# A change to a kernel

A Trainium2 kernel in raw Bass. Each change is traced through the code before it is run; then its result is given, and at the end why.

## The inputs

From the reference program:

~~~python
D_MODEL = 1024
BATCH = 1
SEQ = 1024
DEPTH = 1
DEC_BATCH = 1
DEC_SEQ = 32
PAST_LEN = 256
CHUNK = 64
MEM_LEN = 256
HG_HEADS = 4
HG_DIM = 128
HG_WIDTH = HG_HEADS * HG_DIM
FX_HEADS = 8
FX_DIM = 64
FX_WIDTH = FX_HEADS * FX_DIM
MIX_WIDTH = HG_WIDTH + FX_WIDTH
IN_COLS = 4 * HG_WIDTH + 3 * FX_WIDTH + FX_HEADS
Q_BLOCK = 128
XA_HEADS = 4
XA_DIM = D_MODEL // XA_HEADS
N_GROUPS = 4
EXPERTS_PER_GROUP = 8
N_EXPERTS = N_GROUPS * EXPERTS_PER_GROUP
TOP_K = 2
D_EXPERT = 512
ROW_BLOCK = 128
LN_EPS = 1e-5
RMS_EPS = 1e-6
DN_ALPHA = (2 * DEPTH) ** 0.25
DN_BETA = (8 * DEPTH) ** -0.25
kernel_name = 'hymba_style_hgrn2_fox_hmoe_stream_step'
F32 = jnp.float32
~~~

The reference program's inputs, by name, type and shape:

~~~text
x_prompt: float32 [1, 1024, 1024]
x_sample: float32 [1, 32, 1024]
cache_fox_k: float32 [1, 1, 256, 8, 64]
cache_fox_v: float32 [1, 1, 256, 8, 64]
cache_fox_logf: float32 [1, 1, 256, 8]
state_hgrn: float32 [1, 1, 4, 128, 128]
cache_mem_k: float32 [1, 1, 256, 4, 256]
cache_mem_v: float32 [1, 1, 256, 4, 256]
mem_prompt: float32 [1, 256, 1024]
w_in: float32 [1, 1024, 3592]
fox_fbias: float32 [1, 8]
hgrn_lb: float32 [2, 512]
hgrn_norm_g: float32 [1, 512]
w_out: float32 [1, 1024, 1024]
ln1_g: float32 [1, 1024]
ln1_b: float32 [1, 1024]
xa_wq: float32 [1, 1024, 1024]
xa_wk: float32 [1, 1024, 1024]
xa_wv: float32 [1, 1024, 1024]
xa_wo: float32 [1, 1024, 1024]
ln2_g: float32 [1, 1024]
ln2_b: float32 [1, 1024]
moe_w_group: float32 [1, 1024, 4]
moe_b_group: float32 [1, 4]
moe_w_expert: float32 [1, 1024, 32]
moe_b_expert: float32 [1, 32]
moe_w_gate: float32 [1, 32, 1024, 512]
moe_w_up: float32 [1, 32, 1024, 512]
moe_w_down: float32 [1, 32, 512, 1024]
ln3_g: float32 [1, 1024]
ln3_b: float32 [1, 1024]
~~~

## The kernel

This version passes the check below. Parts that the changes do not touch are left out, as marked.

~~~python
import numpy as np
import concourse.bass as bass
from concourse import mybir
from contextlib import ExitStack
F32 = mybir.dt.float32
I32 = mybir.dt.int32
U32 = mybir.dt.uint32
ALU = mybir.AluOpType
ACT = mybir.ActivationFunctionType
AX = mybir.AxisListType
P = 128
D = 1024
KD = D // P
SEQ, DEC = 1024, 32
T = SEQ + DEC
NT = (T + P - 1) // P
PAST, MEM = 256, 256
HH, HD = 4, 128
FH, FD = 8, 64
XH, XD = 4, 256
G, EG = 4, 8
NE = G * EG
DE = 512
KE = DE // P
C = 96
NS = C // 32
NOVER = (2 * T) // C
NB = NE + NOVER
ALPHA = 2.0 ** 0.25
LN_EPS, RMS_EPS = 1e-5, 1e-6
BANK = 512
BIG = 1.0e30
FAR = 65536.0
KX = FD + 2
ROUND = 1.5 * 2.0 ** 23
CLAMP = 80.0
THIRD = T // 3
TQ = T // 4
C_HG, C_FX = HH * HD, FH * FD
def rows_of(t):
    return P if t < NT - 1 else DEC
def cols_of(t):
    return slice(t * P, t * P + rows_of(t))
def build(nc, io):
    ctx = ExitStack()
    with ctx:
        def sem(name):
            return ctx.enter_context(nc.semaphore(name))
        NCONST = 2000
        consts = ctx.enter_context(nc.sbuf_tensor("consts", [P, NCONST], F32))
        cpos = [0]
        def const(n):
            a = cpos[0]
            cpos[0] += n
            assert cpos[0] <= NCONST, cpos[0]
            return consts[:, a:a + n]
# ... lines 57 to 60 left out
        before = const(P)
# ... lines 62 to 92 left out
        gate2 = const(2 * NS).rearrange("p (b a) -> p b a", a=NS)
# ... lines 94 to 96 left out
        ARENA = 51200
        arena = ctx.enter_context(nc.sbuf_tensor("arena", [P, ARENA], F32))
        XT, W, MIX = 0, KD * T, KD * T + 8192
        R = MIX + KD * T
        def at(a, n):
            assert a + n <= ARENA, (a, n)
            return arena[:, a:a + n]
        def view(_at, names, **n):
            size = 1
            for v in n.values():
                size *= v
            return at(_at, size).rearrange(f"p ({names}) -> p {names}", **n)
# ... lines 109 to 141 left out
        Q_IN, K_IN, Q_ALL, MIDDLE, K_END = range(5)
# ... lines 143 to 158 left out
        EXP = [0, 12288, 24576]
        gu = [view(a, "m k n", m=2, k=KD, n=DE) for a in EXP]
        wd = [view(a + 8192, "k n", k=KE, n=D) for a in EXP]
        xe = view(R + 11776, "a s n", a=2, s=NS, n=256)
        xeT = view(R + 13312, "a s k t", a=3, s=NS, k=KD, t=32)
        hh = view(R + 15616, "s n", s=NS, n=P)
        hhT = view(R + 16000, "a s k t", a=3, s=NS, k=KE, t=32)
        ye = [view(R + 17152 + 768 * a, "s n", s=NS, n=256) for a in range(3)]
        sg = view(R + 19456, "s n", s=NS, n=P)
        ln3_par = view(R + 23552, "i n", i=2, n=D)
        Y_TURNS = [(NE + 2 - i) // 3 for i in range(3)]
        rt = [R + 23552]
        def route(names, **n):
            size = 1
            for v in n.values():
                size *= v
            rt[0] += size
            return view(rt[0] - size, names, **n)
# ... lines 177 to 182 left out
        earlier = route("t n", t=NT + 1, n=NE)
        y_row = route("n a", n=NE, a=NS)
        rt[0] = R + 21504
        gl = route("t n", t=NT, n=G)
        gsel = route("t n", t=NT, n=G)
        big = [route("t n", t=NT, n=NE) for _ in range(4)]
        products = view(rt[0] - 3 * NT * NE, "k n", k=2 * NT, n=NE)
        chosen = route("k t n", k=2, t=NT, n=NE)
        first, second = chosen[:, 0], chosen[:, 1]
        vals = route("i t", i=18, t=NT)
        assert rt[0] <= R + 23552
        rt[0] = R + 19968
        overs = route("i e", i=4, e=NE)
        over3 = route("j e", j=NOVER, e=NE)
        gates = route("n a", n=NB, a=NS)
        tokq = route("n a", n=NB, a=NS)
        none_q = route("n a", n=NB, a=NS)
        assert rt[0] <= R + 21504
        rt[0] = R + 13312
        pick = route("k t r", k=2, t=NT, r=C)
        place = route("k t n", k=2, t=NT, n=2 * NB)
        assert rt[0] <= R + 17408
        g1 = view(0, "t n", t=NT, n=D)
        g2 = view(NT * D, "t n", t=NT, n=D)
        scrap = at(R + 9216, D)
        TAIL = [NT - 1] + list(range(NT - 1))
        psum = ctx.enter_context(nc.psum_tensor("psum", [P, 8 * BANK], F32))
        x2_dram = nc.dram_tensor("x2_rows", [T, D], F32, kind="Internal").ap()
        y_dram = nc.dram_tensor("y_blocks", [NB * C, D], F32, kind="Internal").ap()
# ... lines 212 to 247 left out
        places_ready, row_ready = sem("places_ready"), sem("row_ready")
# ... lines 249 to 254 left out
        g_exp, xt_ready, h_ready, y_ready = (sem(n) for n in ("g_exp", "xt_ready", "h_ready", "y_ready"))
        gate_ready = sem("gate_ready")
        o_w, o_down, o_x = ([sem(f"{n}{i}") for i in range(2)] for n in ("o_w", "o_down", "o_x"))
        o_xt, o_gu, o_h, o_dn, o_y = (sem(n) for n in ("o_xt", "o_gu", "o_h", "o_dn", "o_y"))
        places_stored = sem("places_stored")
        o_gate, o_out = sem("o_gate"), sem("o_out")
# ... lines 261 to 263 left out
        def banked(ps):
            return ps.rearrange("p (b n) -> p b n", n=BANK)[:, :, 0:THIRD]
        def thirds(x):
            return x.rearrange("p (b n) -> p b n", n=THIRD)
        jobs, bank_last, taken = {}, {}, {"act": 0, "dve": 0, "gate": 0, "exp": 0}
        def free_banks(pe, key, banks, consumer):
            need = {}
            for b in banks:
                if b in bank_last:
                    _, _, c, n = jobs[bank_last[b]]
                    need[c] = max(need.get(c, 0), n + 1)
            for c, n in need.items():
                pe.wait_ge(evac[c], n)
            if consumer is not None:
                enter_job(key, banks, consumer)
            return psum[:, banks[0] * BANK:(banks[-1] + 1) * BANK]
        def enter_job(key, banks, consumer):
            assert key not in jobs
            jobs[key] = (len(jobs) + 1, banks, consumer, taken[consumer])
            taken[consumer] += 1
            for b in banks:
                bank_last[b] = key
        def filled(eng, key):
            n, banks, _, _ = jobs[key]
            eng.wait_ge(pe_done, n)
            return psum[:, banks[0] * BANK:(banks[-1] + 1) * BANK]
        def wait_count(eng, s, n):
            if not (isinstance(n, int) and n == 0):
                eng.wait_ge(s, n)
        def emptied(eng, key):
            _, _, c, n = jobs[key]
            eng.wait_ge(evac[c], n + 1)
        used = {"act": 0, "dve": 0, "gate": 0, "exp": 0}
        def take(ins, key):
            _, _, c, n = jobs[key]
            assert used[c] == n, (key, used[c], n)
            used[c] += 1
            ins.then_inc(evac[c], 1)
        def chain_of(eng, s):
            n = [0]
            def link(ins):
                n[0] += 1
                ins.then_inc(s, 1)
                eng.wait_ge(s, n[0])
            return link
# ... lines 309 to 311 left out
        def halves(w):
            v = w.rearrange("(k p) n -> p k n", p=P)
            return v[:, 0:4, :], v[:, 4:8, :]
        def colhalf(w, s):
            return w.rearrange("(p k) n -> p k n", k=KD)[:, :, s * 512:(s + 1) * 512]
        W_ORDER = ["fk", "fq", "fv", "zi", "zf", "zq", "zg", "wo1", "wo0", "wk0", "wk1", "wv0", "wv1",
                   "wq0", "wq1", "xo1", "xo0"]
        W_LAST = {"fk": ("FK", NT - 1), "fq": ("FQ", 3), "fv": ("FV", NT - 2), "zf": ("ZF", 3, 2), "zq": ("ZQ", 3, 2),
# ... lines 320 to 322 left out
        def slot_of(name):
            return W_ORDER.index(name) % 2
        def weights(eng, name):
            n = W_ORDER.index(name)
            eng.wait_ge(w_loaded[n % 2], 16 * (n // 2 + 1))
            return wslot[n % 2]
        assert slot_of("wo0") == 0 and slot_of("xo0") == 0
        FOX = [([0, 1, NT - 1, 2, 3], 3, [[0], [1], [2]], 2),
               ([4, 5, 6, 7], 2, [[0, 1], [2, 3]], 2)]
        FOX_FIRST = [0, 5 * FH]
        FV_LATE = [1, NT - 1, 2, 3, 4, 5, 6, 7]
        FV_STEPS = [(0, s) for s in list(range(3 * FH)) + list(range(5 * FH - 4, 5 * FH)) + [5 * FH + 1, 5 * FH + 3]] \
            + [(1, 0), (1, 1)]
        assert FV_LATE[-1] == NT - 2 and len(FV_STEPS) == 4 * len(FV_LATE)
        def key_blocks(i, h):
            if i < NT - 1:
                return [(ka[0:KX, h, j * P:(j + 1) * P], fv[:, j, h * FD:(h + 1) * FD], P) for j in range(i + 1)]
            return [(kac[0:KX, h, j * P:(j + 1) * P], fvc[:, j, h * FD:(h + 1) * FD], P) for j in range(2)] + \
                [(ka[0:KX, h, SEQ:T], fv[0:DEC, NT - 1, h * FD:(h + 1) * FD], DEC)]
        def score_cols(i):
            return (i + 1) * P if i < NT - 1 else PAST + DEC
        HG = [(h, c) for h in range(HH) for c in range(NT)]
        HALVES = [(name, m, c, half) for name, m in
                  [(n, m) for m in range(HH) for n in ("ZF", "ZQ")] + [("ZG", m) for m in range(HH)]
                  for c in range(3) for half in range(2)]
        PER_HEAD = 12
        def hg_step(u):
            steps = [s for s in range(len(HG) + 2) if PER_HEAD + 5 + 4 * s // 3 == u]
            return steps[0] if steps else None
        def hg_head(u, r):
            h = (u - r) // PER_HEAD
            return h if (u - r) % PER_HEAD == 0 and 0 <= h < HH else None
        def third(c):
            return slice(c * THIRD, (c + 1) * THIRD)
        PAIR = [psum[:, 2 * i * BANK:2 * i * BANK + D] for i in range(4)]
        block = ctx.enter_context(nc.Block())
        @block.tensor
        def _(pe):
            mm = nc.tensor.matmul
            def turn(out, a):
                n = a.shape[0]
                return nc.tensor.transpose(out, a, ident[0:n, 0:n])
            def columns(key, banks, consumer, lhs, rhs):
                ps = free_banks(pe, key, banks, consumer)
                for k in range(KD):
                    for c in range(3):
                        last = mm(ps[:, c * BANK:c * BANK + THIRD], lhs(k), rhs[:, k, c * THIRD:(c + 1) * THIRD],
                                  start=(k == 0), stop=(k == KD - 1))
                last.then_inc(pe_done, 1)
            def rows(key, banks, consumer, lhs, rhs, n, width=512):
                ps = free_banks(pe, key, banks, consumer)
                q = width // 4
# ... lines 375 to 385 left out
            def turn_keys(key, banks, src, n, j):
                ps = free_banks(pe, key, banks, "act")
                for h in range(4):
                    last = turn(ps[0:FD, h * P:h * P + n], src[0:n, (4 * j + h) * FD:(4 * j + h + 1) * FD])
                last.then_inc(pe_done, 1)
# ... lines 391 to 531 left out
            def hg_state(h, c):
                return states[:, h % 2, {0: None, NT - 1: 9}.get(c, c), :] if c else None
            def hg_pe(s):
# ... lines 535 to 559 left out
                if 0 <= s - 2 < len(HG):
                    h, c = HG[s - 2]
                    n = rows_of(c)
                    A = hA[h % 2]
# ... lines 564 to 575 left out
            def next_bank():
                ring[0] += 1
                return ring[0] % 4
# ... lines 579 to 598 left out
            def turn_rows(key, banks, consumer, src, n, strided=True):
                ps = free_banks(pe, key, banks, consumer)
                for k in range(KD):
                    a = src[0:n, k:D:KD] if strided else src[0:n, k * P:(k + 1) * P]
                    last = turn(ps[:, k * P:k * P + n], a)
                last.then_inc(pe_done, 1)
# ... lines 605 to 741 left out
            B_U = [psum[:, a * BANK:(a + 2) * BANK] for a in (0, 2, 4)]
            B_Y = psum[:, 6 * BANK:8 * BANK]
            def gate_up(b, by_tile=False):
                for a in range(NS):
                    if by_tile and a < NS - 1:
                        pe.wait_ge(x0_ready, a + 1)
                    if by_tile and a == NS - 1:
                        pe.wait_ge(xt_ready, 1)
                    for k in range(KD):
                        for j in range(4):
                            out = B_U[b][32 * j:32 * j + 32, a * 256:(a + 1) * 256].rearrange("p (m n) -> p m n", m=2)
                            last = mm(out, xeT[:, b, a, k, :], gu[b][:, :, k, j * P:(j + 1) * P],
                                      start=(k == 0), stop=(k == KD - 1))
                return last
            def down(b):
                for a in range(NS):
                    for k in range(KE):
                        for j in range(4):
                            last = mm(B_Y[32 * j:32 * j + 32, a * 256:(a + 1) * 256], hhT[:, b, a, k, :],
                                      wd[b][:, k, j * 256:(j + 1) * 256], start=(k == 0), stop=(k == KE - 1))
                return last
            def step(e, r, turn_n, first=False):
                s, before_s = r % 3, (r - 1) % 3
                if not first:
                    pe.wait_ge(xt_ready, e + 1)
                pe.wait_ge(wg_in[s], 16 * (turn_n + r // 3) + 16)
                pe.wait_ge(wu_in[s], 16 * (turn_n + r // 3) + 16)
                gate_up(s, first).then_inc(gu_done, 1)
                if not first:
                    pe.wait_ge(h_ready, e)
                    pe.wait_ge(wd_in[before_s], 16 * (turn_n + (r - 1) // 3) + 16)
                    if not isinstance(e, int) or e > 1:
                        pe.wait_ge(y_ready, e - 1)
# ... lines 775 to 784 left out
            pe.wait_ge(tables_ready, 1)
            n_over = pe.value_load(over_i[0:1, NOVER:NOVER + 1], min_val=0, max_val=NOVER)
            O_Y = psum[:, 6 * BANK:8 * BANK]
            def spilled(j, b, turn_n):
                pe.wait_ge(o_xt, j + 1)
                pe.wait_ge(o_w[b], 32 * turn_n + 32)
                if isinstance(j, int):
                    pe.wait_ge(y_ready, NE - 1 + j)
                for a in range(NS):
                    for k in range(KD):
                        for q in range(4):
                            out = psum[32 * q:32 * q + 32, (3 * b + a) * BANK:(3 * b + a) * BANK + 256]
                            last = mm(out.rearrange("p (m n) -> p m n", m=2), xeT[:, b, a, k, :],
                                      gu[b][:, :, k, q * P:(q + 1) * P], start=(k == 0), stop=(k == KD - 1))
                    last.then_inc(o_gu, 1)
                pe.wait_ge(o_down[b], 16 * turn_n + 16)
                if isinstance(j, int) and j == 0:
                    pe.wait_ge(y_ready, NE)
                else:
                    pe.wait_ge(o_y, j)
                for a in range(NS):
                    pe.wait_ge(o_h, 3 * j + a + 1)
                    for k in range(KE):
                        for q in range(4):
                            last = mm(O_Y[32 * q:32 * q + 32, a * 256:(a + 1) * 256], hhT[:, b, a, k, :],
                                      wd[b][:, k, q * 256:(q + 1) * 256], start=(k == 0), stop=(k == KE - 1))
                    if a > 0:
                        last.then_inc(o_dn, 1)
            with pe.If(n_over > 0):
                spilled(0, 0, 0)
            with pe.If(n_over > 1):
                spilled(1, 1, 0)
            with pe.If(n_over > 2):
                with pe.Fori(1, NOVER // 2) as i:
                    for b in range(2):
                        with pe.If(2 * i + b < n_over):
# ... lines 821 to 832 left out
        def _(sp):
# ... lines 834 to 856 left out
            def store(dst, src, s=None):
                outs[0] += 16
                sp.dma_start(dst, src).then_inc(out_done, 16)
# ... lines 860 to 893 left out
            def state_load(h):
                sp.dma_start(states[:, h % 2, 9, :], state_src[h]).then_inc(state_in[h % 2], 16)
            def states_out(h):
                emptied(sp, ("DS", h * NT + NT - 1))
                sp.dma_start(io["state_p"][h], states[:, h % 2, 8, :]).then_inc(state_out[h % 2], 16)
                sp.dma_start(io["state_s"][h], states[:, h % 2, 0, :]).then_inc(state_out[h % 2], 16)
# ... lines 900 to 918 left out
            def rows_in(t):
                return io["x_prompt"][0, t * P:(t + 1) * P, :] if t < NT - 1 else io["x_sample"][0]
# ... lines 921 to 944 left out
            def x2_out(t):
                sp.wait_ge(ln_ready, NT + t + 1)
                sp.dma_start(x2_dram[t * P:t * P + rows_of(t), :], x2[0:rows_of(t), t, :]).then_inc(x2_stored, 16)
# ... lines 948 to 967 left out
            def dyn(w, e):
                return w[bass.ds(e, 1)].rearrange("a p k n -> (a p) k n")
            def load_gate_up(e, s):
                sp.wait_ge(gu_done, e - 2)
                sp.dma_start(gu[s][:, 0], dyn(gate_w, e)).then_inc(wg_in[s], 16)
                sp.dma_start(gu[s][:, 1], dyn(up_w, e)).then_inc(wu_in[s], 16)
            def load_down(e, s):
                sp.wait_ge(y_done, e - 2)
                sp.dma_start(wd[s], dyn(down_w, e)).then_inc(wd_in[s], 16)
# ... lines 977 to 984 left out
            sp.wait_ge(tables_ready, 1)
            n_over = sp.value_load(over_i[0:1, NOVER:NOVER + 1], min_val=0, max_val=NOVER)
            def spilled(j, b):
                e = sp.value_load(over_i[0:1, bass.ds(j, 1)], min_val=0, max_val=NE - 1)
                if isinstance(j, int):
                    sp.wait_ge(gu_done, NE - 1 + j)
                else:
                    sp.wait_ge(o_gu, 3 * j - 3)
                sp.dma_start(gu[b][:, 0], dyn(gate_w, e)).then_inc(o_w[b], 16)
                sp.dma_start(gu[b][:, 1], dyn(up_w, e)).then_inc(o_w[b], 16)
                if isinstance(j, int):
                    sp.wait_ge(y_done, NE - 1 + j)
                else:
                    sp.wait_ge(o_dn, 2 * j - 2)
                sp.dma_start(wd[b], dyn(down_w, e)).then_inc(o_down[b], 16)
            with sp.If(n_over > 0):
# ... lines 1001 to 1025 left out
        def _(act):
            A = nc.scalar.activation
            link = chain_of(act, act_chain)
            def copy_job(key, out, src):
                take(A(out, src, ACT.Copy), key)
            def turned_keys(key, dst, col, n, j):
                ps = filled(act, key).rearrange("p (h t) -> p h t", t=P)
                copy_job(key, dst[0:FD, 4 * j:4 * j + 4, col:col + n], ps[0:FD, :, 0:n])
# ... lines 1034 to 1090 left out
            def head_exp(h, piece):
# ... lines 1092 to 1102 left out
                elif piece == 3:
                    act.wait_ge(arg_in_ready, h + 1)
                    if h >= 2:
                        act.wait_ge(ro_ready, h - 1)
                    A(H[:, K_IN, :], H[:, Q_IN, :], ACT.Exp, scale=-1.0).then_inc(exp_done, 1)
                else:
                    A(H[:, Q_IN, :], H[:, Q_IN, :], ACT.Exp).then_inc(exp_done, 1)
            def hg_act(s):
                if s < len(HG):
                    n = rows_of(HG[s][1])
                    copy_job(("KE", s), keT[0:n, s % 3, :], filled(act, ("KE", s))[0:n, 0:P])
                if 0 <= s - 2 < len(HG):
                    h, c = HG[s - 2]
                    n = rows_of(c)
                    copy_job(("HO", s - 2), hq[:, h, c * P:c * P + n], filled(act, ("HO", s - 2))[:, 0:n])
                    if c == NT - 1:
                        act.wait_ge(evac["act"], jobs[("HO", s - 2)][3] + 1)
                        A(hA[h % 2][:, K_IN, :], hq[:, h, :], ACT.Square).then_inc(sq_ready, 1)
            act.wait_ge(fv_out, 32)
            for u, (name, m, c, half) in enumerate(HALVES):
                if half == 1:
# ... lines 1124 to 1130 left out
                    else:
                        if m:
                            act.wait_ge(gated, 3 * (m - 1) + c + 1)
                        A(tmp[:, third(c)], ps, ACT.Exp, scale=-1.0).then_inc(g_exped, 1)
                if hg_step(u) is not None:
                    hg_act(hg_step(u))
# ... lines 1137 to 1148 left out
                if h is not None:
# ... lines 1150 to 1153 left out
                    emptied(act, ("SS", h, 2))
                    A(root, root, ACT.Exp, scale=-0.5).then_inc(rms_ready, 1)
            def ln_scale(u, n):
                act.wait_ge(var_ready, u + 1)
                link(A(lnv[0:n, u % 2:u % 2 + 1], meanvar[0:n, u % 2, 1:2], ACT.Ln, bias=eps_ln[0:n, :]))
                A(rstd[0:n, u % 2:u % 2 + 1], lnv[0:n, u % 2:u % 2 + 1], ACT.Exp, scale=-0.5).then_inc(rstd_ready, 1)
            for i in range(2):
                act.wait_ge(state_out[i], 32 * HH // 2)
# ... lines 1162 to 1203 left out
            act.wait_ge(route_sum, 1)
            A(gl, gl, ACT.Exp).then_inc(route_exped, 1)
            A(vals[:, 4, :], vals[:, 4, :], ACT.Exp).then_inc(route_exped, 1)
            B_Y = psum[:, 6 * BANK:8 * BANK]
            gate_rows = [psum[:, a * BANK:a * BANK + NS * 256].rearrange("p (s m n) -> p s m n", m=2, n=P)[:, :, 0, :]
                         for a in (0, 2, 4)]
            def store_y(rows, slot, s):
                for q in range(4):
                    act.dma_start(rows[:, 256 * q:256 * q + 256].rearrange("(a t) n -> t a n", t=32),
                                  ye[slot][32 * q:32 * q + 32]).then_inc(s, 16)
            def y_rows(e, b, slot, turn_n):
                act.wait_ge(y_done, e + 1)
                act.wait_ge(gate_ready, e + 1)
                wait_count(act, y_out[slot], 16 * NS * turn_n)
                for a in range(NS):
                    last = A(ye[slot][:, a, :], B_Y[:, a * 256:(a + 1) * 256], ACT.Copy, scale=gate2[:, b, a:a + 1])
                last.then_inc(y_ready, 1)
            def act_step(e, r, turn_n):
                act.wait_ge(gu_done, e + 1)
                if not isinstance(e, int) or e > 0:
                    act.wait_ge(h_ready, e)
                A(sg, gate_rows[r % 3], ACT.Exp, scale=-1.0).then_inc(g_exp, 1)
                if not isinstance(e, int) or e > 0:
                    y_rows(e - 1, (r - 1) % 2, (r - 1) % 3, turn_n + (r - 1) // 3)
# ... lines 1228 to 1234 left out
            act.wait_ge(tables_ready, 1)
            n_over = act.value_load(over_i[0:1, NOVER:NOVER + 1], min_val=0, max_val=NOVER)
            O_Y = psum[:, 6 * BANK:8 * BANK]
            def spilled(j, b):
                if isinstance(j, int) and j == 0:
                    act.wait_ge(h_ready, NE)
                else:
                    act.wait_ge(o_h, 3 * j)
                for a in range(NS):
                    act.wait_ge(o_gu, 3 * j + a + 1)
                    A(sg[:, a, :], psum[:, (3 * b + a) * BANK:(3 * b + a) * BANK + P], ACT.Exp, scale=-1.0)\
                        .then_inc(g_exp, 1)
                act.wait_ge(o_gate, j + 1)
                act.wait_ge(o_dn, 2 * j + 1)
                if isinstance(j, int):
                    act.wait_ge(y_out[b], 16 * NS * Y_TURNS[b])
                for a in range(2):
                    A(ye[b][:, a, :], O_Y[:, a * 256:(a + 1) * 256], ACT.Copy, scale=gate2[:, b, a:a + 1])
                act.wait_ge(o_dn, 2 * j + 2)
                A(ye[b][:, 2, :], O_Y[:, 512:768], ACT.Copy, scale=gate2[:, b, 2:3]).then_inc(o_y, 1)
                act.wait_ge(o_y, j + 1)
                store_y(y_dram[bass.ds(j * C + NE * C, C), :], b, o_out)
                act.wait_ge(o_out, 64 * j + 64)
                A(lnv[:, 0:1], eps_ln, ACT.Copy)
            with act.If(n_over > 0):
                spilled(0, 0)
            with act.If(n_over > 1):
                spilled(1, 1)
            with act.If(n_over > 2):
                with act.Fori(1, NOVER // 2) as i:
                    for b in range(2):
                        with act.If(2 * i + b < n_over):
                            spilled(2 * i + b, b)
            for i in range(3):
                act.wait_ge(y_out[i], 16 * NS * Y_TURNS[i])
            A(rstd[:, 1:2], eps_ln, ACT.Copy).then_inc(fin_ready, 1)
            for u, t in enumerate(TAIL):
                n = rows_of(t)
# ... lines 1273 to 1275 left out
                link(A(scrap[0:n, :], y, ACT.Copy, accum_out=total))
                A(neg_mean, total, ACT.Copy, scale=-1.0 / D).then_inc(mean_ready, 1)
                act.wait_ge(mean_ready, u + 1)
                link(A(scrap[0:n, :], y, ACT.Square, bias=neg_mean, accum_out=squares))
                link(A(log_var, squares, ACT.Ln, bias=eps_ln[0:n, :], scale=1.0 / D))
                A(scale, log_var, ACT.Exp, scale=-0.5).then_inc(rstd_ready, 1)
        @block.vector
        def _(dve):
            V = nc.vector
            link = chain_of(dve, dve_chain)
            TS, TT, STT = V.tensor_scalar, V.tensor_tensor, V.scalar_tensor_tensor
            def copy_job(key, out, src):
                take(V.tensor_copy(out, src), key)
            def copy_rows(key, out, n):
                ps = filled(dve, key)
                if n == DEC:
                    for j in range(4):
                        last = V.tensor_copy(out[:, j * P:(j + 1) * P], ps[DEC * j:DEC * j + DEC, 0:P])
                    take(last, key)
                else:
                    copy_job(key, out, ps[0:n, :])
# ... lines 1297 to 1314 left out
            dve.wait_ge(evac["dve"], jobs[("FF",)][3] + 1)
            STT(ffe[0:FH, :], ffz[0:FH, :], -1.0, ffz[0:FH, :], ALU.mult, ALU.min).then_inc(ff_nabs, 1)
            dve.wait_ge(ff_logged, 1)
            STT(fflf[0:FH, :], ffz[0:FH, :], 0.0, ffe[0:FH, :], ALU.min, ALU.subtract).then_inc(logf_ready, 1)
            dve.wait_ge(logf_ready, 1)
            dve.wait_ge(cache_loaded, 16 * 3)
# ... lines 1321 to 1323 left out
            def running(out, src, start):
                keep = one_col[0:FH, :].to_broadcast([FH, src.shape[1]])
                return V.tensor_tensor_scan(out, keep, src, start, ALU.mult, ALU.add)
# ... lines 1327 to 1329 left out
            link(TS(dc[0:FH, :], dc[0:FH, :], -1.0, None, ALU.mult))
            TS(ffe[0:FH, :], ffz[0:FH, :], -1.0, None, ALU.mult).then_inc(decay_ready, 1)
            copy_job(("FV", 0), fv[:, 0, :], filled(dve, ("FV", 0)))
            lf_ps = filled(dve, ("LF",))
# ... lines 1334 to 1382 left out
            def forget_third(h, c):
                f = hk[:, h % 2, third(c)]
                emptied(dve, ("ZF", h, c))
                link(TS(f, f, 1.0, None, ALU.add))
                link(V.reciprocal(f, f))
                last = TS(f, f, lb1[:, h:h + 1], lb[:, h:h + 1], ALU.mult, ALU.add)
                if c == 2:
                    last.then_inc(f_ready, 1)
            def keys_and_sums(h):
                k = hk[:, h % 2, :]
                dve.wait_ge(f_logged, h + 1)
                TS(k, k, -1.0, 1.0, ALU.mult, ALU.add).then_inc(k_ready, 1)
                for c in range(NT):
                    b = hb[:, h % 2, cols_of(c)]
                    last = V.tensor_tensor_scan(b, one_col.to_broadcast([P, rows_of(c)]), b, 0.0, ALU.mult, ALU.add)
                last.then_inc(b_ready, 1)
            def middle_arg(h):
                dve.wait_ge(b_ready, h + 1)
                if h >= 2:
                    dve.wait_ge(pe_done, jobs[("HO", (h - 2) * NT + NT - 1)][0])
                b = hb[:, h % 2, 0:SEQ].rearrange("p (c l) -> p c l", l=P)
                o = hA[h % 2][:, MIDDLE, 0:SEQ].rearrange("p (c l) -> p c l", l=P)
                mid = b[:, :, 63:64].to_broadcast([P, 8, 64])
                TT(o[:, :, 0:64], mid, b[:, :, 0:64], ALU.subtract)
                TT(o[:, :, 64:P], b[:, :, 64:P], mid, ALU.subtract).then_inc(arg_mid_ready, 1)
            def clamp_arg(h):
                dve.wait_ge(arg_in_taken, h + 1)
                a = hA[h % 2][:, Q_IN, :]
                TS(a, a, CLAMP, -CLAMP, ALU.min, ALU.max).then_inc(arg_in_ready, 1)
            def query(h, piece):
                H = hA[h % 2]
                emptied(dve, ("ZQ", h, 2))
                dve.wait_ge(exp_done, 5 * h + (1, 2, 5)[piece])
                if piece == 0:
                    o = H[:, MIDDLE, 0:SEQ].rearrange("p (c l) -> p c l", l=P)[:, :, 64:P]
                    q = hq[:, h, 0:SEQ].rearrange("p (c l) -> p c l", l=P)[:, :, 64:P]
                    TT(o, o, q, ALU.mult)
                elif piece == 1:
                    TT(H[:, Q_ALL, :], H[:, Q_ALL, :], hq[:, h, :], ALU.mult)
                else:
                    TT(H[:, Q_IN, :], H[:, Q_IN, :], hq[:, h, :], ALU.mult).then_inc(hA_dve, 1)
            def read_out(h):
                dve.wait_ge(rms_ready, h + 1)
                TT(hq[:, h, :], hq[:, h, :], hA[h % 2][:, K_IN, :], ALU.mult).then_inc(ro_ready, 1)
                dve.wait_ge(ro_ready, h + 1)
            def gate_third(m, c):
                g = tmp[:, third(c)]
                dve.wait_ge(g_exped, 3 * m + c + 1)
                link(TS(g, g, 1.0, None, ALU.add))
                link(V.reciprocal(g, g))
                ps = filled(dve, ("ZG", m, c))[:, 0:THIRD]
                take(STT(g, ps, gain[:, m:m + 1], g, ALU.mult, ALU.mult), ("ZG", m, c))
                emptied(dve, ("ZG", m, c))
            def gate_head(m, c):
                last = TT(mixT[:, m, third(c)], mixT[:, m, third(c)], tmp[:, third(c)], ALU.mult)
                last.then_inc(gated, 1)
            def hg_dve(s):
# ... lines 1440 to 1448 left out
                if 0 <= s - 1 < len(HG):
                    h, c = HG[s - 1]
                    ps = filled(dve, ("DS", s - 1))
                    S = states[:, h % 2]
# ... lines 1453 to 1499 left out
            def norm(u, t, g, b):
                n = rows_of(t)
                y = x1[0:n, t, :]
                V.bn_stats(stats[0:n, u % 2, 0:6], y[:, 0:512])
                link(V.bn_stats(stats[0:n, u % 2, 6:12], y[:, 512:D]))
                V.bn_aggr(meanvar[0:n, u % 2, :], stats[0:n, u % 2, :]).then_inc(var_ready, 1)
                dve.wait_ge(var_ready, u + 1)
                STT(y, y, meanvar[0:n, u % 2, 0:1], g[0:n, :], ALU.subtract, ALU.mult).then_inc(normed, 1)
                dve.wait_ge(normed, u + 1)
                dve.wait_ge(rstd_ready, u + 1)
                STT(y, y, rstd[0:n, u % 2:u % 2 + 1], b[0:n, :], ALU.mult, ALU.add).then_inc(ln_ready, 1)
            dve.wait_ge(lnp_loaded, 64)
            for t in range(NT):
# ... lines 1513 to 1527 left out
                def up(x, n):
                    return x[:, t].unsqueeze(2).to_broadcast([P, nt, n])
                def along(x, n):
                    return x.unsqueeze(1).to_broadcast([P, nt, n])
# ... lines 1532 to 1567 left out
            for s in range(NT + 4):
                if s < NT:
                    n = rows_of(s)
                    ps = filled(dve, ("XS", s)).rearrange("p (h m) -> p h m", m=MEM)
                    link(V.tensor_reduce(xmx[0:n, s % 2, :], ps[0:n, :, :], AX.X, ALU.max, negate=True))
                    TS(xmx[0:n, s % 2, :], xmx[0:n, s % 2, :], XD ** -0.5, None, ALU.mult).then_inc(xmax_ready, 1)
                    emptied(dve, ("XS", s))
                    link(V.reciprocal(xrv[0:n, s % 2, :], xsm[0:n, s % 2, :]))
# ... lines 1576 to 1610 left out
            RR, OO, EE, TA, TB_ = (vals[:, i:i + 2, :].rearrange("p k t -> p (k t)") for i in (5, 7, 9, 13, 15))
            kt = chosen.rearrange("p k t n -> p (k t) n")
            def of_chosen(src, dst):
                link(TT(products, kt, src.unsqueeze(1).to_broadcast([P, 2 * NT, NE]), ALU.mult))
                link(V.tensor_reduce(dst, products, AX.X, ALU.add))
            of_chosen(e_iota, EE)
            rk = filled(dve, ("RK",))
            V.tensor_copy(overs[:, 0, :], rk[:, NT * NE:(NT + 1) * NE])
            copy_job(("RK",), v, rk[:, 0:NT * NE].rearrange("p (t n) -> p t n", n=NE))
            dve.wait_ge(evac["dve"], jobs[("RK",)][3] + 1)
            cnt, ovn, oend, ost = (overs[:, i, :] for i in range(4))
            link(TS(ovn, cnt, 1.0 / C, -(C / 2 + 0.5) / C, ALU.mult, ALU.add))
            link(TS(ovn, ovn, ROUND, -ROUND, ALU.add, ALU.add))
            link(TS(ovn, ovn, 0.0, None, ALU.max))
            link(V.tensor_tensor_scan(oend, one_col.to_broadcast([P, NE]), ovn, 0.0, ALU.mult, ALU.add))
            link(TT(ost, oend, ovn, ALU.subtract))
            link(TT(products.rearrange("p (k t) n -> p k t n", k=2), chosen, v.unsqueeze(1).to_broadcast([P, 2, NT, NE]), ALU.mult))
            link(V.tensor_reduce(RR, products, AX.X, ALU.add))
            of_chosen(ost, OO)
            link(TS(TB_, RR, 1.0 / C, -(C / 2 - 0.5) / C, ALU.mult, ALU.add))
            link(TS(TB_, TB_, ROUND, -ROUND, ALU.add, ALU.add))
            STT(RR, TB_, -float(C), RR, ALU.mult, ALU.add).then_inc(places_ready, 1)
            link(TS(TA, TB_, 1.0, None, ALU.is_ge))
            link(TT(OO, OO, TB_, ALU.add))
            link(STT(OO, OO, float(NE - 1), EE, ALU.add, ALU.subtract))
            link(TT(OO, OO, TA, ALU.mult))
            link(TT(EE, EE, OO, ALU.add))
            dve.wait_ge(places_ready, 1)
            for k, (E, GG) in enumerate(((E1, GA), (E2, GB))):
                for t0, t1 in ((0, NT - 1), (NT - 1, NT)):
                    n, nt = rows_of(t0), t1 - t0
                    def along(x):
                        return x[0:n, t0:t1].unsqueeze(2).to_broadcast([n, nt, NB])
# ... lines 1644 to 1675 left out
            def silu_up(b, n):
                TS(sg, sg, 1.0, None, ALU.add).then_inc(silu_step, 1)
                dve.wait_ge(silu_step, n + 1)
                V.reciprocal(sg, sg).then_inc(silu_step, 1)
                dve.wait_ge(silu_step, n + 2)
                TT(sg, sg, halves_of[b][:, :, 0, :], ALU.mult).then_inc(silu_step, 1)
                dve.wait_ge(silu_step, n + 3)
                TT(hh, sg, halves_of[b][:, :, 1, :], ALU.mult).then_inc(silu_step, 1)
                dve.wait_ge(silu_step, n + 4)
            def turn_h(b):
                return V.transpose(hhT[:, b], hh.rearrange("p s (d k) -> p s k d", k=KE))
            def turn_x(b, s):
                return V.transpose(xeT[:, s], xe[:, b].rearrange("p s (d k) -> p s k d", k=KD))
            def x_turned(e, r, turn_n):
                dve.wait_ge(xe_in[r % 2], 16 * NS * (turn_n + (r + 1) // 2))
                if not isinstance(e, int) or e > 2:
                    dve.wait_ge(gu_done, e - 2)
                turn_x(r % 2, r % 3).then_inc(xt_ready, 1)
            def dve_expert(e, r, turn_n, last_one=False):
                b, s = r % 2, r % 3
                if not last_one:
                    x_turned(e + 1, r + 1, turn_n)
                dve.wait_ge(g_exp, e + 1)
                silu_up(s, 4 * e)
                if not isinstance(e, int) or e > 2:
                    dve.wait_ge(y_done, e - 2)
                turn_h(s).then_inc(h_ready, 1)
                if not isinstance(e, int) or e > 1:
                    dve.wait_ge(y_ready, e - 1)
                V.tensor_copy(gate2[:, b:b + 1, :], gates[:, bass.ds(e, 1), :]).then_inc(gate_ready, 1)
            for a in range(NS):
                dve.wait_ge(x0_in[a], 16)
                V.transpose(xeT[:, 0, a], xe[:, 0, a].rearrange("p (d k) -> p k d", k=KD))\
                    .then_inc(x0_ready if a < NS - 1 else xt_ready, 1)
            for e in range(7):
                dve_expert(e, e, 0)
            with dve.Fori(1, (NE - 2) // 6) as i:
                for r in range(1, 7):
                    dve_expert(6 * i + r, r, 3 * i)
            dve_expert(NE - 1, NE - 1, 0, last_one=True)
            n_over = dve.value_load(over_i[0:1, NOVER:NOVER + 1], min_val=0, max_val=NOVER)
            def spilled(j, b, turn_n):
                dve.wait_ge(o_x[b], 16 * NS * turn_n + 16 * NS)
                turn_x(b, b).then_inc(o_xt, 1)
                if isinstance(j, int):
                    dve.wait_ge(y_ready, NE - 1 + j)
                    dve.wait_ge(y_done, NE - 1 + j)
                else:
                    dve.wait_ge(o_y, j - 1)
                    dve.wait_ge(o_dn, 2 * j - 2)
                V.tensor_copy(gate2[:, b:b + 1, :], gates[:, bass.ds(j + NE, 1), :]).then_inc(o_gate, 1)
                for a in range(NS):
                    n, s_a = 12 * j + 4 * NE + 4 * a, sg[:, a, :]
                    gate, up = (psum[:, (3 * b + a) * BANK + m * P:(3 * b + a) * BANK + m * P + P] for m in range(2))
                    dve.wait_ge(g_exp, 3 * j + NE + a + 1)
                    TS(s_a, s_a, 1.0, None, ALU.add).then_inc(silu_step, 1)
                    dve.wait_ge(silu_step, n + 1)
                    V.reciprocal(s_a, s_a).then_inc(silu_step, 1)
                    dve.wait_ge(silu_step, n + 2)
                    TT(s_a, s_a, gate, ALU.mult).then_inc(silu_step, 1)
                    dve.wait_ge(silu_step, n + 3)
                    TT(hh[:, a, :], s_a, up, ALU.mult).then_inc(silu_step, 1)
                    dve.wait_ge(silu_step, n + 4)
                    V.transpose(hhT[:, b, a], hh[:, a, :].rearrange("p (d k) -> p k d", k=KE)).then_inc(o_h, 1)
            with dve.If(n_over > 0):
                spilled(0, 0, 0)
# ... lines 1742 to 1750 left out
            for u in range(NT + 2):
                if u < NT:
# ... lines 1753 to 1759 left out
                    else:
                        dve.wait_ge(pair_ready, u)
                        pair = PAIR[u % 4][0:n, :]
                    STT(y, y, ALPHA, pair, ALU.mult, ALU.add).then_inc(sum_ready, 1)
                if 1 <= u <= NT:
                    t = TAIL[u - 1]
# ... lines 1766 to 1777 left out
        def _(pool):
            Q = nc.gpsimd
# ... lines 1780 to 1824 left out
            def keys(h):
                H = hA[h % 2]
                o = H[:, MIDDLE, 0:SEQ].rearrange("p (c l) -> p c l", l=P)[:, :, 0:64]
                k = hk[:, h % 2, 0:SEQ].rearrange("p (c l) -> p c l", l=P)[:, :, 0:64]
                pool.wait_ge(exp_done, 5 * h + 1)
                Q.tensor_tensor(o, o, k, ALU.mult)
                pool.wait_ge(exp_done, 5 * h + 3)
                Q.tensor_tensor(H[:, K_END, :], H[:, K_END, :], hk[:, h % 2, :], ALU.mult)
                pool.wait_ge(exp_done, 5 * h + 4)
                Q.tensor_tensor(H[:, K_IN, :], H[:, K_IN, :], hk[:, h % 2, :], ALU.mult).then_inc(hA_pool, 1)
# ... lines 1835 to 1847 left out
            link(Q.memset(pick[:, 1, NT - 1, :], 0.0))
            pool.wait_ge(places_ready, 1)
            for t in range(NT):
                n = rows_of(t)
# ... lines 1852 to 1854 left out
            pool.wait_ge(tables_ready, 1)
            y_quarters = y_dram.rearrange("t (q n) -> (t q) n", q=4)
            def scatter(e):
                pool.wait_ge(y_ready, e + 1)
                for a in range(NS):
                    pool.indirect_dma_start(out=y_quarters,
                                            out_offset=bass.IndirectOffsetOnAxis(ap=y_idx[:, e, a:a + 1], axis=0),
                                            in_=ye[e % 3][:, a, :], in_offset=None,
                                            bounds_check=4 * NE * C - 1, oob_is_err=False).then_inc(y_out[e % 3], 16)
            x2_quarters = x2_dram.rearrange("t (q n) -> (t q) n", q=4)
            def gather(e, b, done):
                for a in range(NS):
                    pool.indirect_dma_start(out=xe[:, b, a, :], out_offset=None, in_=x2_quarters,
                                            in_offset=bass.IndirectOffsetOnAxis(ap=tok_idx[:, e, a:a + 1], axis=0),
                                            bounds_check=4 * T - 1, oob_is_err=False)\
                        .then_inc(done[a], 16)
            for e in range(NE):
                if e == 2:
# ... lines 1873 to 1875 left out
                if e >= 2:
                    pool.wait_ge(xt_ready, e - 1)
                gather(e, e % 2, [xe_in[e % 2]] * NS if e else x0_in)
                if e >= 5:
                    scatter(e - 5)
            n_over = pool.value_load(over_i[0:1, NOVER:NOVER + 1], min_val=0, max_val=NOVER)
            for j in range(NOVER):
                if j == 2:
                    for e in range(NE - 3, NE):
                        scatter(e)
                with pool.If(n_over > j):
                    if j < 2:
                        pool.wait_ge(xt_ready, NE - 1 + j)
                    else:
                        pool.wait_ge(o_xt, j - 1)
                    gather(NE + j, j % 2, [o_x[j % 2]] * NS)
                if j < 2:
                    scatter(NE - 5 + j)
            pool.wait_ge(fin_ready, 1)
            for t in TAIL:
                n = rows_of(t)
                for k, gathered in enumerate((g1, g2)):
                    pool.indirect_dma_start(out=gathered[0:n, t, :], out_offset=None, in_=y_dram,
                                            in_offset=bass.IndirectOffsetOnAxis(ap=dest_i[0:n, k, t:t + 1], axis=0))\
                        .then_inc(g_in[t], 16)
_INS = ["x_prompt", "x_sample", "cache_fox_k", "cache_fox_v", "cache_fox_logf", "state_hgrn", "cache_mem_k",
# ... lines 1902 to 1904 left out
_OUTS = [("y_p", (SEQ, D)), ("y_s", (DEC, D)), ("fox_k_p", (SEQ, C_FX)), ("fox_v_p", (SEQ, C_FX)),
         ("logf_p", (SEQ, FH)), ("state_p", (HH, HD, HD)), ("mem_k", (MEM, D)), ("mem_v", (MEM, D)),
         ("fox_k_s", (DEC, C_FX)), ("fox_v_s", (DEC, C_FX)), ("logf_s", (DEC, FH)), ("state_s", (HH, HD, HD))]
_SHAPES = [(1, SEQ, D), (1, DEC, D), (1, 1, SEQ, FH, FD), (1, 1, SEQ, FH, FD), (1, 1, SEQ, FH), (1, 1, HH, HD, HD),
           (1, 1, MEM, XH, XD), (1, 1, MEM, XH, XD), (1, 1, DEC, FH, FD), (1, 1, DEC, FH, FD), (1, 1, DEC, FH),
           (1, 1, HH, HD, HD)]
def kernel(**inputs):
# ... lines 1912 to 1915 left out
    for name in _INS:
        a = np.ascontiguousarray(inputs[name])
        arrays[f"in_{name}"] = a
        io[name] = nc.dram_tensor(f"in_{name}", a.shape, mybir.dt.from_np(a.dtype), kind="ExternalInput").ap()
    for name, shape in _OUTS:
        io[name] = nc.dram_tensor(f"out_{name}", shape, F32, kind="ExternalOutput").ap()
# ... lines 1922 to 1925 left out
~~~

## The check

Each version is built for the chip and then run in the instruction-level simulator with its race detector on. The run must end, and the outputs must be finite and agree with the reference within bounds. A version can fail by a data race, a semaphore race, a deadlock, NaN or inf, wrong values, a read of memory that it has not written, or a refusal by the build. The simulator fills memory that was never written with NaN and refuses most reads of bytes that still belong to an earlier tile.

## Change 1, to the kernel above

~~~diff
--- before.py
+++ after.py
@@ -24,7 +24,8 @@
 KE = DE // P
 C = 96
 NS = C // 32
-NOVER = (2 * T) // C
+OVER_ROWS = C - 32
+NOVER = 32
 NB = NE + NOVER
 ALPHA = 2.0 ** 0.25
 LN_EPS, RMS_EPS = 1e-5, 1e-6
@@ -193,7 +194,7 @@
         assert rt[0] <= R + 23552
         rt[0] = R + 19968
         overs = route("i e", i=4, e=NE)
-        over3 = route("j e", j=NOVER, e=NE)
+        over3 = view(R + 21504 + 2 * NT * G, "j e", j=NOVER, e=NE)
         gates = route("n a", n=NB, a=NS)
         tokq = route("n a", n=NB, a=NS)
         none_q = route("n a", n=NB, a=NS)
@@ -790,7 +791,7 @@
                 pe.wait_ge(o_w[b], 32 * turn_n + 32)
                 if isinstance(j, int):
                     pe.wait_ge(y_ready, NE - 1 + j)
-                for a in range(NS):
+                for a in (1, 2):
                     for k in range(KD):
                         for q in range(4):
                             out = psum[32 * q:32 * q + 32, (3 * b + a) * BANK:(3 * b + a) * BANK + 256]
@@ -802,14 +803,13 @@
                     pe.wait_ge(y_ready, NE)
                 else:
                     pe.wait_ge(o_y, j)
-                for a in range(NS):
-                    pe.wait_ge(o_h, 3 * j + a + 1)
+                for a in (1, 2):
+                    pe.wait_ge(o_h, 2 * j + a)
                     for k in range(KE):
                         for q in range(4):
                             last = mm(O_Y[32 * q:32 * q + 32, a * 256:(a + 1) * 256], hhT[:, b, a, k, :],
                                       wd[b][:, k, q * 256:(q + 1) * 256], start=(k == 0), stop=(k == KE - 1))
-                    if a > 0:
-                        last.then_inc(o_dn, 1)
+                    last.then_inc(o_dn, 1)
             with pe.If(n_over > 0):
                 spilled(0, 0, 0)
             with pe.If(n_over > 1):
@@ -989,7 +989,7 @@
                 if isinstance(j, int):
                     sp.wait_ge(gu_done, NE - 1 + j)
                 else:
-                    sp.wait_ge(o_gu, 3 * j - 3)
+                    sp.wait_ge(o_gu, 2 * j - 2)
                 sp.dma_start(gu[b][:, 0], dyn(gate_w, e)).then_inc(o_w[b], 16)
                 sp.dma_start(gu[b][:, 1], dyn(up_w, e)).then_inc(o_w[b], 16)
                 if isinstance(j, int):
@@ -1207,10 +1207,6 @@
             B_Y = psum[:, 6 * BANK:8 * BANK]
             gate_rows = [psum[:, a * BANK:a * BANK + NS * 256].rearrange("p (s m n) -> p s m n", m=2, n=P)[:, :, 0, :]
                          for a in (0, 2, 4)]
-            def store_y(rows, slot, s):
-                for q in range(4):
-                    act.dma_start(rows[:, 256 * q:256 * q + 256].rearrange("(a t) n -> t a n", t=32),
-                                  ye[slot][32 * q:32 * q + 32]).then_inc(s, 16)
             def y_rows(e, b, slot, turn_n):
                 act.wait_ge(y_done, e + 1)
                 act.wait_ge(gate_ready, e + 1)
@@ -1239,21 +1235,23 @@
                 if isinstance(j, int) and j == 0:
                     act.wait_ge(h_ready, NE)
                 else:
-                    act.wait_ge(o_h, 3 * j)
-                for a in range(NS):
-                    act.wait_ge(o_gu, 3 * j + a + 1)
+                    act.wait_ge(o_h, 2 * j)
+                for a in (1, 2):
+                    act.wait_ge(o_gu, 2 * j + a)
                     A(sg[:, a, :], psum[:, (3 * b + a) * BANK:(3 * b + a) * BANK + P], ACT.Exp, scale=-1.0)\
                         .then_inc(g_exp, 1)
                 act.wait_ge(o_gate, j + 1)
                 act.wait_ge(o_dn, 2 * j + 1)
                 if isinstance(j, int):
                     act.wait_ge(y_out[b], 16 * NS * Y_TURNS[b])
-                for a in range(2):
-                    A(ye[b][:, a, :], O_Y[:, a * 256:(a + 1) * 256], ACT.Copy, scale=gate2[:, b, a:a + 1])
+                A(ye[b][:, 1, :], O_Y[:, 256:512], ACT.Copy, scale=gate2[:, b, 1:2])
                 act.wait_ge(o_dn, 2 * j + 2)
                 A(ye[b][:, 2, :], O_Y[:, 512:768], ACT.Copy, scale=gate2[:, b, 2:3]).then_inc(o_y, 1)
                 act.wait_ge(o_y, j + 1)
-                store_y(y_dram[bass.ds(j * C + NE * C, C), :], b, o_out)
+                rows = y_dram[bass.ds(j * C + NE * C + 32, OVER_ROWS), :]
+                for q in range(4):
+                    act.dma_start(rows[:, 256 * q:256 * q + 256].rearrange("(a t) n -> t a n", t=32),
+                                  ye[b][32 * q:32 * q + 32, 1:3]).then_inc(o_out, 16)
                 act.wait_ge(o_out, 64 * j + 64)
                 A(lnv[:, 0:1], eps_ln, ACT.Copy)
             with act.If(n_over > 0):
@@ -1619,7 +1617,7 @@
             copy_job(("RK",), v, rk[:, 0:NT * NE].rearrange("p (t n) -> p t n", n=NE))
             dve.wait_ge(evac["dve"], jobs[("RK",)][3] + 1)
             cnt, ovn, oend, ost = (overs[:, i, :] for i in range(4))
-            link(TS(ovn, cnt, 1.0 / C, -(C / 2 + 0.5) / C, ALU.mult, ALU.add))
+            link(TS(ovn, cnt, 1.0 / OVER_ROWS, 0.5 - (C + 0.5) / OVER_ROWS, ALU.mult, ALU.add))
             link(TS(ovn, ovn, ROUND, -ROUND, ALU.add, ALU.add))
             link(TS(ovn, ovn, 0.0, None, ALU.max))
             link(V.tensor_tensor_scan(oend, one_col.to_broadcast([P, NE]), ovn, 0.0, ALU.mult, ALU.add))
@@ -1627,9 +1625,10 @@
             link(TT(products.rearrange("p (k t) n -> p k t n", k=2), chosen, v.unsqueeze(1).to_broadcast([P, 2, NT, NE]), ALU.mult))
             link(V.tensor_reduce(RR, products, AX.X, ALU.add))
             of_chosen(ost, OO)
-            link(TS(TB_, RR, 1.0 / C, -(C / 2 - 0.5) / C, ALU.mult, ALU.add))
+            link(TS(TB_, RR, 32.0, 1.0 / OVER_ROWS, ALU.max, ALU.mult))
+            link(TS(TB_, TB_, 0.5 / OVER_ROWS - 1.0, None, ALU.add))
             link(TS(TB_, TB_, ROUND, -ROUND, ALU.add, ALU.add))
-            STT(RR, TB_, -float(C), RR, ALU.mult, ALU.add).then_inc(places_ready, 1)
+            STT(RR, TB_, -float(OVER_ROWS), RR, ALU.mult, ALU.add).then_inc(places_ready, 1)
             link(TS(TA, TB_, 1.0, None, ALU.is_ge))
             link(TT(OO, OO, TB_, ALU.add))
             link(STT(OO, OO, float(NE - 1), EE, ALU.add, ALU.subtract))
@@ -1715,8 +1714,8 @@
             dve_expert(NE - 1, NE - 1, 0, last_one=True)
             n_over = dve.value_load(over_i[0:1, NOVER:NOVER + 1], min_val=0, max_val=NOVER)
             def spilled(j, b, turn_n):
-                dve.wait_ge(o_x[b], 16 * NS * turn_n + 16 * NS)
-                turn_x(b, b).then_inc(o_xt, 1)
+                dve.wait_ge(o_x[b], 32 * turn_n + 32)
+                V.transpose(xeT[:, b, 1:3], xe[:, b, 1:3].rearrange("p s (d k) -> p s k d", k=KD)).then_inc(o_xt, 1)
                 if isinstance(j, int):
                     dve.wait_ge(y_ready, NE - 1 + j)
                     dve.wait_ge(y_done, NE - 1 + j)
@@ -1724,10 +1723,10 @@
                     dve.wait_ge(o_y, j - 1)
                     dve.wait_ge(o_dn, 2 * j - 2)
                 V.tensor_copy(gate2[:, b:b + 1, :], gates[:, bass.ds(j + NE, 1), :]).then_inc(o_gate, 1)
-                for a in range(NS):
-                    n, s_a = 12 * j + 4 * NE + 4 * a, sg[:, a, :]
+                for a in (1, 2):
+                    n, s_a = 8 * j + 4 * NE + 4 * (a - 1), sg[:, a, :]
                     gate, up = (psum[:, (3 * b + a) * BANK + m * P:(3 * b + a) * BANK + m * P + P] for m in range(2))
-                    dve.wait_ge(g_exp, 3 * j + NE + a + 1)
+                    dve.wait_ge(g_exp, 2 * j + NE + a)
                     TS(s_a, s_a, 1.0, None, ALU.add).then_inc(silu_step, 1)
                     dve.wait_ge(silu_step, n + 1)
                     V.reciprocal(s_a, s_a).then_inc(silu_step, 1)
@@ -1862,8 +1861,8 @@
                                             in_=ye[e % 3][:, a, :], in_offset=None,
                                             bounds_check=4 * NE * C - 1, oob_is_err=False).then_inc(y_out[e % 3], 16)
             x2_quarters = x2_dram.rearrange("t (q n) -> (t q) n", q=4)
-            def gather(e, b, done):
-                for a in range(NS):
+            def gather(e, b, done, tiles=range(NS)):
+                for a in tiles:
                     pool.indirect_dma_start(out=xe[:, b, a, :], out_offset=None, in_=x2_quarters,
                                             in_offset=bass.IndirectOffsetOnAxis(ap=tok_idx[:, e, a:a + 1], axis=0),
                                             bounds_check=4 * T - 1, oob_is_err=False)\
@@ -1888,7 +1887,7 @@
                         pool.wait_ge(xt_ready, NE - 1 + j)
                     else:
                         pool.wait_ge(o_xt, j - 1)
-                    gather(NE + j, j % 2, [o_x[j % 2]] * NS)
+                    gather(NE + j, j % 2, [o_x[j % 2]] * NS, (1, 2))
                 if j < 2:
                     scatter(NE - 5 + j)
             pool.wait_ge(fin_ready, 1)
~~~

### Trace

1. The diff, in order.
 - Constants: `OVER_ROWS = 64`, `NOVER` 22→32, `NB` 54→64.
 - `over3` leaves the R+19968 route for R+21504+72; `gates`, `tokq`, `none_q` and `place` grow with NB.
 - PE `spilled`: a runs over (1, 2); counts on `o_gu`, `o_h` change, and `o_dn` loses its `if a > 0`.
 - SP: `o_gu` threshold becomes 2j-2.
 - ACT: `store_y` removed; the spilled exps, copies and stores cover tiles 1 and 2.
 - DVE routing: formulas for `ovn`, `TB_`, `RR`. DVE spilled: `o_x` threshold, transpose slice, `silu_step` and `g_exp` bases.
 - Pool: `gather` takes `tiles`; overflow gathers use (1, 2).

2. Space. R = 8448+8192+8448 = 25088.
 - From R+19968: `overs` 128, three tables of 64·3 = 192 each, 704 in all, ending R+20672, below R+21504.
 - `pick` is 2·9·96 = 1728 and `place` 2·9·128 = 2304: 4032 of the 4096 floats up to R+17408. The margin is 64 floats (256 bytes), and the assertion holds.
 - `over3` is 32·32 = 1024 floats, R+21576 to R+22600.
 - `y_dram` grows through NB. `tok_idx` and `over_i` are declared in omitted lines, so their total cannot be formed.

3. What does `over3` now overlay? `gl` and `gsel` take 36 each, so `big` starts exactly at R+21576 and ends at R+22728, where `chosen` begins. `over3` covers big[0..2] and 160 floats of big[3], and touches neither `chosen` nor `vals`. `products` is big[1] and big[2]; its last printed use is `of_chosen(ost, OO)`, whose reduce is linked. `v` has its last printed read in the linked `TT(products..., chosen, v...)`. The rank matmul has finished, because `filled(dve, ("RK",))` precedes. The lines that write `over3` are in 1644-1675, left out; `oend`, which they would need, is ready only after the `v` copy. If they follow `of_chosen`, the overlay is safe on DVE order with links. No printed line reads `big` after that point.

4. Are the block counts right? `ovn = cnt/64 + 0.5 - 96.5/64`. At cnt=96 this is 0.492→0, at 97 it is 0.508→1, at 160 it is 1.492→1, at 161 it is 1.508→2. At cnt=0 it is about -1, raised to 0.
 Can the sum exceed 32? An expert's first overflow costs 97 rows and each further one 64, with 2112 rows in all and at most 1056 per expert. Two experts give 15 each, 30; three give 3+⌊1821/64⌋ = 31; four give 4+26 = 30. The maximum is 31, so 32 suffices.

5. Positions. `max(RR,32)/64`, then `+0.5/64-1`, then round. RR=0..32 gives -0.492→0; 95 gives 0.492→0; 96 gives 0.508→1; 159 gives 1.492→1; 160→2. `RR - 64·TB_` sends 96→32 and 159→95, and leaves 0..95 alone. Overflow rows therefore lie in 32..95, which are tiles 1 and 2. The block is EE → ost+TB_+31, that is NE+ost for the first one. The new `TS` pair on `TB_` is linked on both sides, and `STT` follows a link.

6. Gather and transpose. Each overflow gather posts two DMAs, 32 on `o_x[b]`. DVE waits for `32*turn_n + 32`: j=0 → 32, j=2 → 64, j=31 → 15·32+32 = 512. Could the next gather's increments fill an earlier wait? Pool waits `o_xt` ≥ j-1 before gather j, which follows the transpose of j-2, so only one pair is in flight per semaphore. Shapes agree: `xeT[:, b, 1:3]` is [128,2,8,32] and the rearranged input [128,2,8,32].

7. PE and ACT counts. `o_gu` rises by 2 per block.
 - ACT waits 2j+a: j=0 → 1, 2; j=5 → 11, 12; j=31 → 63, 64.
 - SP waits 2j-2 before reloading gu[b], which is the total after block j-2.
 - `o_h` rises by 2; PE waits 2j+1 and 2j+2, and ACT waits 2j before rewriting `sg`.
 - `o_dn` now follows every a, still 2 per block: ACT waits 2j+1 and 2j+2, SP and DVE wait 2j-2.
 - `g_exp` stands at 32+2j before block j; DVE waits 32+2j+a.
 - `silu_step` stands at 128+8j; n = 128+8j+4(a-1). At j=31 and a=2, n=380 and the last wait is 384 = 128+8·32.
 All agree.

8. PSUM. The up/gate tiles sit in banks 3b+1 and 3b+2. While DVE reads bank 3b+1, ACT reads and PE writes 3b+2, a separate bank; DVE waits for `g_exp` before touching a bank that ACT read. For `O_Y`, a=1 is bank 6 and a=2 bank 7. ACT reads bank 6 only after `o_dn` 2j+1, when PE has moved to bank 7. Does dropping a=0 leave accumulation without a clear? Each group has `start=(k == 0)`, and by the Trainium skill's PSUM page that clears the bits over the bank and quadrants written. The groups run one after another, so no open group is cleared. Block j+1 rewrites bank 6 after `o_y` ≥ j+1.

9. Reuse of the other buffers. DVE transposes block j only after `silu_up` work of j-1, which needed `g_exp` of j-1 and so `o_gu` of j-1; PE finishes in program order, so xeT reads of j-2 are done. hhT[b] is guarded by `o_dn` ≥ 2j-2, or `y_done` for j<2 (31 for expert 30's slot 0, 32 for expert 31's slot 1).

10. Store. `rows` begins at (32+j)·96+32, 64 rows; for j=31 it ends at 6144 = NB·C, in bounds. `"(a t) n -> t a n"` gives [32,2,256], matching `ye[b][32*q:32*q + 32, 1:3]`. Four DMAs give 64, matching `64 * j + 64`. ACT waits for `o_y` j+1 first, so tile 1 and tile 2 copies have completed in FIFO order. Rows 0..31 of overflow blocks are not written by the stores in `spilled`; does the tail read them? By step 5 `dest` never points there, though the line forming `dest_i` is left out. Tile 0 of `ye[b]` is neither written nor read.

11. `store_y` removed: any other caller? The expert path writes y through Pool's `scatter`, and Y_TURNS counts 48 per expert from scatters alone, so no printed caller remains. Lines 1228-1234 are unseen.

12. Deadlock? Pool j=0 waits `xt_ready` 31 and scatters 27; j=1 scatters 28; at j=2 it scatters 29..31 before it waits on `o_xt`. ACT's `y_out` waits at j=0 and 1 are met before that point. The loops `Fori(1, NOVER // 2)` run i=1..15, reaching j=31, as does Pool's `range(NOVER)`.

13. Hidden consumers of NB: `place` yields 2·NB = 128 columns, and three tiles make 384, within a 512-float bank; as a stationary operand 128 columns also fits. The iota sizes are in omitted lines.

14. Weighing. No printed line yields a fault. The riskiest access is `over3` over the `big` tiles; it is closed by the last linked reduce in `of_chosen(ost, OO)` if the writer comes later. Residual risks are the unseen const and route totals and the place of that writer. The forecast is a pass.

Verdict before the run: it passes the check (chance of passing: 83 in 100).

### Result

The version passed the check.

## Why change 1 passed

A near version failed with a data race:

~~~text
PsumBankConflict: PSUM bank conflict (core 0): Activation READ(psum) and the earlier PE WRITE(psum) both use PSUM bank 1, partitions 0-31, and nothing orders them: the earlier instruction is PE instruction #7744 and engine Activation is only synchronized with PE instructions through #7735.
Prior Instruction I-4940 :  PE Matmult out=[dt.float32@psum_set+512:[[4096, 32], [1, 256]]] in=[dt.float32@arena_set+1024:[[51200, 128], [4096, 2], [1, 128]], dt.float32@arena_set+38720:[[51200, 128], [1, 32]]] start_tensor_calc=False stop_tensor_calc=False tile_size=(128, 32) tile_position=(0, 0) 
[cut]
~~~

From that version to this one:

~~~diff
--- before.py
+++ after.py
@@ -792,5 +792,5 @@
                 if isinstance(j, int):
                     pe.wait_ge(y_ready, NE - 1 + j)
-                for a in range(NS):
+                for a in (1, 2):
                     for k in range(KD):
                         for q in range(4):
@@ -804,12 +804,11 @@
                 else:
                     pe.wait_ge(o_y, j)
-                for a in range(NS):
-                    pe.wait_ge(o_h, 3 * j + a + 1)
+                for a in (1, 2):
+                    pe.wait_ge(o_h, 2 * j + a)
                     for k in range(KE):
                         for q in range(4):
                             last = mm(O_Y[32 * q:32 * q + 32, a * 256:(a + 1) * 256], hhT[:, b, a, k, :],
                                       wd[b][:, k, q * 256:(q + 1) * 256], start=(k == 0), stop=(k == KE - 1))
-                    if a > 0:
-                        last.then_inc(o_dn, 1)
+                    last.then_inc(o_dn, 1)
             with pe.If(n_over > 0):
                 spilled(0, 0, 0)
@@ -1725,8 +1724,8 @@
                     dve.wait_ge(o_dn, 2 * j - 2)
                 V.tensor_copy(gate2[:, b:b + 1, :], gates[:, bass.ds(j + NE, 1), :]).then_inc(o_gate, 1)
-                for a in range(NS):
-                    n, s_a = 12 * j + 4 * NE + 4 * a, sg[:, a, :]
+                for a in (1, 2):
+                    n, s_a = 8 * j + 4 * NE + 4 * (a - 1), sg[:, a, :]
                     gate, up = (psum[:, (3 * b + a) * BANK + m * P:(3 * b + a) * BANK + m * P + P] for m in range(2))
-                    dve.wait_ge(g_exp, 3 * j + NE + a + 1)
+                    dve.wait_ge(g_exp, 2 * j + NE + a)
                     TS(s_a, s_a, 1.0, None, ALU.add).then_inc(silu_step, 1)
                     dve.wait_ge(silu_step, n + 1)
~~~

The riskiest spot is the pairing of `o_gu` counts with PSUM tiles in the overflow block. ACT waits `act.wait_ge(o_gu, 2 * j + a)` and then reads bank 3b+a. This is sound only if PE's increment number 2j+a closes tile a. `for a in (1, 2):` on PE, with `last.then_inc(o_gu, 1)` inside that loop, keeps it so: in block 0 count 1 closes bank 1 and count 2 closes bank 2.

The near version kept `for a in range(NS):` on PE. Count 1 then closed tile 0, and ACT's Exp read bank 1 while PE was still filling it. The message fits: `psum_set+512` is bank 1, and 38720 = 38400 + 256 + 64 is xeT slot 0, tile 1, k=2. Activation is synchronized only through #7735. Eight matmuls of tile 1 (k=0 and 1) fit between that and #7744, so #7735 is likely the last of tile 0.

The deciding rule comes from the message and from the Trainium skill's PSUM page: two engines on one bank and quadrant need an order between them.

The near version's DVE line `3 * j + NE + a + 1` asks for 35 in block 0, where ACT reaches only 34. That would likely stall later (not run).

On a chip. No chip run of this version is shown, and a pass in the simulator leaves that open.

The trace in hindsight. The forecast was right. One reason in step 8 is false: "The groups run one after another" holds between tiles but not within one, because `for q in range(4)` sits inside the k loop and keeps four groups open in one bank. Each has its own 32-partition quadrant, and a start clears only the quadrants it writes, so the conclusion of step 8 stands. Step 7 decides it: two `o_gu` increments per block against ACT waits of 1 and 2, 11 and 12, 63 and 64, with `g_exp` at 32+2j and `silu_step` ending at 384, all of which recount. Step 8 supplies the banks, 3b+1 and 3b+2. Steps 3, 10, 11 and 13 lean on left-out lines: the writer of `over3`, the forming of `dest_i`, other callers of `store_y`, and the consumer of `place`; "three tiles" in step 13 is a guess. The pass settles these for the tested inputs. The bound of 31 overflow blocks in step 4 rests on its arithmetic, which recounts.

To carry over. When a loop drops a tile, check in each producer and consumer that the n-th increment still closes the tile read after the n-th wait; PSUM needs this bank by bank.
